# A change to a kernel

A Trainium2 kernel in raw Bass. Each change is traced through the code before it is run; then its result is given, and at the end why.

## The inputs

From the reference program:

~~~python
D_MODEL = 1024
BATCH = 1
SEQ = 512
DEPTH = 2
DEC_BATCH = 8
DEC_SEQ = 1
PAST_LEN = 1024
PAGE_SIZE = 128
DN_HEADS = 4
DN_DK = 128
DN_DV = 128
DN_CONV = 4
DN_CHUNK = 64
DA_HEADS = 4
DA_DH = 64
DA_DV = 2 * DA_DH
FFN_DIM = ((8 * D_MODEL // 3 + 127) // 128) * 128
PLE_DIM = 256
Q_BLOCK = 128
RMS_EPS = 1e-6
DN_QK = DN_HEADS * DN_DK
DN_V = DN_HEADS * DN_DV
DN_CONV_CH = 2 * DN_QK + DN_V
DA_QK = DA_HEADS * 2 * DA_DH
DA_V = DA_HEADS * DA_DV
IN_WIDTHS = (DN_CONV_CH, DN_V, DN_HEADS, DN_HEADS, DA_QK, DA_QK, DA_V, D_MODEL, D_MODEL)
D_IN = DN_CONV_CH + DN_V + 2 * DN_HEADS + 2 * DA_QK + DA_V + 2 * D_MODEL
kernel_name = "hybrid_deltanet_diffattn_macaron_step"
~~~

The reference program's inputs, by name, type and shape:

~~~text
x_prompt: float32 [1, 512, 1024]
x_sample: float32 [8, 1, 1024]
cache_k: float32 [2, 80, 128, 4, 128]
cache_v: float32 [2, 80, 128, 4, 128]
state_delta: float32 [2, 8, 4, 128, 128]
state_conv: float32 [2, 8, 3, 1536]
page_table: int32 [8, 8]
p_prompt: float32 [2, 1, 512, 256]
p_sample: float32 [2, 8, 1, 256]
norm_ffn1: float32 [2, 1024]
ffn1_w1: float32 [2, 1024, 2816]
ffn1_w3: float32 [2, 1024, 2816]
ffn1_w2: float32 [2, 2816, 1024]
norm_mix: float32 [2, 1024]
w_in: float32 [2, 1024, 5640]
dn_conv_w: float32 [2, 4, 1536]
dn_a_log: float32 [2, 4]
dn_dt_bias: float32 [2, 4]
dn_norm: float32 [2, 128]
da_lambda_q1: float32 [2, 64]
da_lambda_k1: float32 [2, 64]
da_lambda_q2: float32 [2, 64]
da_lambda_k2: float32 [2, 64]
da_norm: float32 [2, 128]
w_a: float32 [2, 512, 1024]
w_b: float32 [2, 512, 1024]
w_o: float32 [2, 1024, 1024]
norm_ffn2: float32 [2, 1024]
ffn2_w1: float32 [2, 1024, 2816]
ffn2_w3: float32 [2, 1024, 2816]
ffn2_w2: float32 [2, 2816, 1024]
norm_ple: float32 [2, 1024]
w_ple_gate: float32 [2, 1024, 1024]
w_ple: float32 [2, 256, 1024]
norm_final: float32 [1024]
~~~

## The kernel

This version passes the check below. Parts that the changes do not touch are left out, as marked.

~~~python
import math
from contextlib import ExitStack
import numpy as np
import concourse.bass as bass
from concourse import mybir
ALU = mybir.AluOpType
ACT = mybir.ActivationFunctionType
AXX = mybir.AxisListType.X
F32 = mybir.dt.float32
R32 = mybir.dt.float32r
I32 = mybir.dt.int32
P = 128
D = 1024
KD = D // P
SEQ = 512
NSEQ = 8
T = SEQ + NSEQ
# ... lines 18 to 24 left out
NPAGE = 8
# ... lines 26 to 28 left out
HD = 64
# ... lines 30 to 38 left out
C_ID, C_ONE, C_SLOPE, C_LI, C_OML, C_EPS, NCC = 0, 128, 256, 260, 262, 264, 266
B_UP1, B_IN, B_GATE, B_O, B_UP2, B_PLE, NB = 0, 38, 52, 64, 68, 106, 112
NV = 5 * H
G_GAIN, G_CONV, G_VEC, G_LAM = 0, 76, 172, 174 + 4 * NV
NG = G_LAM + 8 * HD
# ... lines 44 to 56 left out
def core_constants():
# ... lines 58 to 62 left out
    for l in range(DEPTH):
        li = 0.8 - 0.6 * math.exp(-0.3 * l)
        c[:, C_LI + l] = li
# ... lines 66 to 103 left out
class Track:
    def __init__(self, sem, steps, iters, bias):
        self.sem, self.steps, self.iters, self.bias, self.count = sem, steps, iters, bias, 0
# ... lines 107 to 113 left out
    def begin(self, layer, i=0):
        n = len(self.steps)
        return layer * (self.iters * n) + i * n + self.bias
def hybrid_trunk(nc, A, O):
    ctx = ExitStack()
    with ctx:
# ... lines 120 to 133 left out
        X = sb("X", [P, KD, T])
        h_at = top.at
        Hh = sb("Hh", [P, KD, T], R32)
        Hl = sb("Hl", [P, KD, T], R32)
        ring_at = top.at
        raw_at = top.at
        raw = sb("raw", [P, 2, 2048])
        whi_at = top.at
        whi = sb("whi", [P, 2, 2048], R32)
        wlo_at = top.at
        wlo = sb("wlo", [P, 2, 2048], R32)
        CC = sb("CC", [P, NCC])
        R = sb("R", [P, T])
        acc = sb("acc", [P, T])
        par = sb("par", [P, G_LAM])
        gains, convw, bcast = par[:, G_GAIN:G_CONV], par[:, G_CONV:G_VEC], par[:, G_VEC:G_LAM]
        gda = sb("gda", [P, 1])
        nlam = sb("nlam", [P, 1])
        pages = sb("pages", [1, NSEQ * NPAGE], I32)
# ... lines 153 to 156 left out
        ta = sb("ta", [P, 2, T])
# ... lines 158 to 218 left out
        S, Sd, vn = hr.sb("S", [P, 2, H, P]), hr.sb("Sd", [P, H, P]), hr.sb("vn", [P, 2, 2 * P])
# ... lines 220 to 239 left out
        lrow = z.sb("lrow", [P, 8 * HD])
        lpr = z.sb("lpr", [P, 4 * HD])
        lsum = z.sb("lsum", [P, 4])
# ... lines 243 to 247 left out
        ident = CC[:, C_ID:C_ID + P]
        ones = CC[:, C_ONE:C_ONE + P]
        eps = CC[:, C_EPS:C_EPS + 1]
        def sem(name):
            return ctx.enter_context(nc.semaphore(name))
        NE = 102
        NH = 32
        FREE = 2
        raw_ready = [sem("raw_ready0"), sem("raw_ready1")]
        hi_done = sem("hi_done")
        split_done = sem("split_done")
# ... lines 259 to 262 left out
        hh_ready = sem("hh_ready")
        h_ready = sem("h_ready")
        h_free = sem("h_free")
        sq_ready = sem("sq_ready")
        acc_ready = sem("acc_ready")
# ... lines 268 to 271 left out
        ta_ready, silu_done = sem("ta_ready"), sem("silu_done")
        g_ready, gh_done, gl_done = sem("g_ready"), sem("gh_done"), sem("gl_done")
        outs = sem("outs")
        passed = {n: sem(f"passed_{n}") for n in ("sp", "pe", "dve", "act", "pool")}
        NORMS = 4
        def stand(eng, name):
            eng.sem_inc(passed[name], 1)
        def pair(b):
            return ps[:, b:b + 2, 0:HT]
        def halves(t):
            return t.rearrange("p (a c) -> p a c", a=2)
# ... lines 283 to 289 stand in the diff
        cv_ready = sem("cv_ready")
        cv_done = sem("cv_done")
        cm_load, ba_load, sc_load = sem("cm_load"), sem("ba_load"), sem("sc_load")
        tail_out, s_out, kv_out, st_out = (sem(n) for n in ("tail_out", "s_out", "kv_out", "st_out"))
        st_load, p_load = [sem("st_load0"), sem("st_load1")], sem("p_load")
        k_load = [sem(f"k_load{n}") for n in range(4)]
        t_pe = track("t_pe", "ba tok gcum sab")
        t_dve = track("t_dve", "csam ba bt ax g kdx sexp sab")
        t_act = track("t_act", "csam w beta softplus decays asam")
        t_pool = track("t_pool", "w")
        l_act = track("l_act", "sq0 sq1 rt0 rt1", 4)
# ... lines 301 to 333 left out
        p_act = track("p_act", "hi")
        p_dve = track("p_dve", "lo")
# ... lines 336 to 338 left out
        def cache_pages(sp_, cache, L, t):
            s, half = (t % NSEQ, t // NSEQ) if t < 16 else ((t - 16) // 2, t % 2)
            for g in range(4):
                pg = sp_.value_load(pages[0:1, s * NPAGE + half * 4 + g:s * NPAGE + half * 4 + g + 1],
                                    min_val=0, max_val=A["cache_v"].shape[1] - 1)
# ... lines 344 to 348 left out
        def _(sp_):
            def load(L, n, p, src, cols=2048):
                sp_.wait_ge(split_done, L * NB + (n + 1))
                half = cols // 2
                for a0 in (0, half):
                    sp_.dma_start(raw[:, p, a0:a0 + half], src[:, a0:a0 + half]).then_inc(raw_ready[p], 16)
            def dyn(w, L, i):
                return w[L, bass.ds(i, 1)].rearrange("o p c -> p (o c)")
            def ffn(L, nb, up, down, first=0):
                with sp_.Fori(first, KF // 2) as i:
                    for p in range(2):
                        load(L, nb + 2 * i + p, p, dyn(up, L, 2 * i + p))
                with sp_.Fori(0, KD) as i:
                    for hf in range(2):
                        load(L, nb + KF + 2 * i + hf, hf, dyn(down, L, 2 * i + hf), cols=11 * P)
            def seq(L, n0, n1):
                for n in range(n0, n1):
                    load(L, n, n % 2, A["w_in"][L, n - B_IN])
            def state_load(L, b):
                sp_.dma_start(st[b][:, :, :], A["state_delta"][L, 4 * b:4 * b + 4].rearrange("s h k v -> k s h v")
                              ).then_inc(st_load[b], 16)
            def state_store(L, b):
# ... lines 371 to 385 stand in the diff
                sp_.wait_ge(evac, L * NE + (FREE + 30))
                sp_.dma_start(CM[:, :], A["const_mix"]).then_inc(cm_load, 16)
                sp_.dma_start(scin[:, :, :], A["state_conv"][L]).then_inc(sc_load, 16)
                sp_.dma_start(wba[:, :, :], A["w_ba"][L]).then_inc(ba_load, 16)
                seq(L, B_IN + 2, B_IN + 10)
                sp_.wait_ge(t_dve.sem, t_dve.at("csam", L))
                sp_.wait_ge(sc_load, L * 16 + 16)
                sp_.dma_start(O["conv_tail"][L], rawtail[:, :, :]).then_inc(tail_out, 16)
                sp_.dma_start(O["conv_old"][L], scin[:, :, 8:24]).then_inc(tail_out, 16)
                seq(L, B_IN + 10, B_IN + 14)
# ... lines 396 to 401 stand in the diff
                state_load(L, 1)
                sp_.wait_ge(block_done, L * NB + (B_GATE + FREE))
                state_load(L, 0)
                for t in range(2, 4):
                    cache_pages(sp_, A["cache_k"], L, t)
                for t in range(4, 16):
                    sp_.wait_ge(q_pe.sem, q_pe.at(f"k{t - 4}", L))
                    cache_pages(sp_, A["cache_k"], L, t)
                    if t == 12:
                        state_store(L, 0)
                for t in range(16, 32):
                    sp_.wait_ge(q_pe.sem, q_pe.at(f"k{t - 4}" if t < 20 else f"v{t - 20}", L))
                    cache_pages(sp_, A["cache_v"], L, t)
                    if t == 19:
                        state_store(L, 1)
                    if t == 23:
                        sp_.wait_ge(st_out, L * 32 + 32)
                        load(L, B_GATE, 0, A["w_gate"][L, 0])
# ... lines 420 to 424 left out
                load(L, B_GATE + 1, 1, A["w_gate"][L, 1])
                sp_.wait_ge(a_pe.sem, a_pe.at("out3", L))
                sp_.dma_start(PT[:, :, :], A["p"][L]).then_inc(p_load, 16)
                for n in range(2, 8):
                    load(L, B_GATE + n, n % 2, A["w_gate"][L, n])
                for n in range(4):
                    load(L, B_GATE + 8 + n, n % 2, A["w_ab"][L, n])
                for n in range(4):
                    load(L, B_O + n, n % 2, A["w_o"][L, n])
                ffn(L, B_UP2, A["ffn2_up"], A["ffn2_down"])
                for n in range(2):
                    load(L, B_PLE + n, n, A["w_ple"][L, n], cols=1024)
                for n in range(4):
                    load(L, B_PLE + 2 + n, n % 2, A["w_ple_gate"][L, n])
                if L + 1 < DEPTH:
                    for p in range(2):
                        load(L, NB + p, p, A["ffn1_up"][L + 1, p])
# ... lines 442 to 475 left out
        def _(pe):
            def product(slot, cols, ks, ms, rh, rl, bank, starts=True, stops=True, before=None, k0=0, at=0, done=block_done, each=None):
                for k in range(ks):
                    if before:
                        before(k)
                    if each and k:
                        last.then_inc(each, 1)
                    for m in range(ms):
                        o = at + k * cols + m * P
                        h, l = whi[:, slot, o:o + P], wlo[:, slot, o:o + P]
                        for n, (w, x) in enumerate(((h, rh), (h, rl), (l, rh))):
                            for c in range(2):
                                last = nc.tensor.matmul(ps[:, bank + 2 * m + c, 0:HT], w,
                                                        x[:, k0 + k, c * HT:(c + 1) * HT],
                                                        start=starts and k == 0 and n == 0,
                                                        stop=stops and k == ks - 1 and n == 2)
                last.then_inc(done, 1)
            def split_ready(L, n):
                pe.wait_ge(split_done, L * NB + n + (FREE + 1))
            def banks_ready(L, u):
                pe.wait_ge(evac, L * NE + u + 1)
            def h_wait(L, nj):
                def wait(k):
                    pe.wait_ge(h_ready, L * NH + (FREE + KD * nj + k + 1))
                    if k == KD - 1:
                        norm_sum(L, nj)
                return wait
            def block8(L, n, u, p, nj, k=KD, rh=Hh, rl=Hl, before=None, k0=0):
                split_ready(L, n)
                banks_ready(L, u)
                if p == 1 and nj is not None:
                    pe.wait_ge(rt_ready, L * NORMS + (nj + 1))
                product(p, 256, k, 2, rh, rl, 4 * p, before=before, k0=k0)
            def block_low(L, n, u, i, mid=None):
                split_ready(L, n)
                for m in range(2):
                    if m == 0:
                        if i % 8:
                            pe.wait_ge(half_evac, L * 16 + i)
                        else:
                            banks_ready(L, u)
                    elif i:
                        pe.wait_ge(evac, L * NE + u + FREE)
                    for k in range(KD):
                        o = k * 256 + m * P
                        h, l = whi[:, n % 2, o:o + P], wlo[:, n % 2, o:o + P]
                        if n == B_GATE and m == 0:
                            pe.wait_ge(hl_done, L * KD + k + 1)
                        for t, (w, x) in enumerate(((h, Hh), (h, Hl), (l, Hh))):
                            for c in range(2):
                                last = nc.tensor.matmul(ps[:, 2 * m + c, 0:HT], w, x[:, k, c * HT:(c + 1) * HT],
                                                        start=k == 0 and t == 0, stop=k == KD - 1 and t == 2)
                    last.then_inc(block_done if m else half_done, 1)
                    if m == 0 and mid:
                        mid()
            def norm_sum(L, nj):
                pe.wait_ge(acc_ready, L * NH + KD * (nj + 1))
# ... lines 533 to 540 stand in the diff
                with pe.Fori(1, KF // 2) as i:
                    for p in range(2):
                        block8(L, nb + 2 * i + p, ub + 2 * i + p, p, nj)
                with pe.Fori(0, KD // 2) as i:
                    for j in range(4):
                        m, hf = j // 2, j % 2
                        split_ready(L, nb + KF + 4 * i + j)
                        if hf == 0:
                            banks_ready(L, ub + KF + 2 * i + m)
                        pe.wait_ge(gl_done, L * 2 * KF + (hid * KF + 11 * (hf + 1) + FREE))
                        product(hf, P, 11, 1, Gh, Gl, 4 * m, starts=hf == 0, stops=hf == 1, k0=11 * hf)
            def tr(out, in_, rows=P):
                return nc.tensor.transpose(out, in_, CC[0:rows, C_ID:C_ID + rows])
# ... lines 554 to 560 stand in the diff
                with pe.Fori(1, 3) as i:
                    for p in range(2):
                        block8(L, 38 + 2 * i + p, 30 + 2 * i + p, p, 1)
                def l2_sum(i, p):
                    pe.wait_ge(l_act.sem, l_act.at(f"sq{p}", L, i))
                    if i or p:
                        pe.wait_ge(l_act.sem, l_act.at("rt0", L, i) if p else l_act.at("rt1", L, i - 1))
                    else:
                        pe.wait_ge(t_dve.sem, t_dve.at("ba", L))
                    for c in range(2):
# ... lines 571 to 576 left out
                pe.wait_ge(evac, L * NE + (37 + FREE))
                for k in range(KD):
                    for n, (w, x) in enumerate(((wbah, Hh), (wbah, Hl), (wbal, Hh))):
# ... lines 580 to 606 left out
                nc.tensor.matmul(ps[:, 6, 128:192], CC[0:NSEQ, C_ONE:C_ONE + P], sexp[:, :, :, :].rearrange("p a s h -> p (a s h)"),
# ... lines 608 to 636 left out
                def tokens(p):
                    k = 2 * (p % 2)
                    if p < 2:
                        banks_ready(L, 45)
# ... lines 641 to 840 left out
                for l in levels:
# ... lines 842 to 847 left out
                    elif l == 4:
# ... lines 849 to 858 left out
                    elif l == 2:
                        state_outer(0, 2)
                    elif l == 3:
# ... lines 862 to 869 left out
                for i in range(NI + 2):
# ... lines 871 to 889 left out
                    elif i >= NI:
# ... lines 891 to 913 left out
                pe.wait_ge(evac, L * NE + (52 + FREE))
                for i in range(4):
                    n, u = B_GATE + 8 + i, 52 + 2 * i
                    split_ready(L, n)
                    for j in range(2):
                        banks_ready(L, u + j)
                        if j and i == 0:
                            pe.wait_ge(n_dve.sem, n_dve.at("yl7", L))
                        product(n % 2, 256, 4, 2, Yh, Yl, 4 * j, k0=4 * j, at=1024 * j, done=block_done if j else a_done)
                for i in range(4):
                    block8(L, B_O + i, 60 + i, i % 2, None, rh=Mh, rl=Ml,
                           before=(lambda k: pe.wait_ge(g_dve.sem, g_dve.at(f"l{k // 2}", L))) if i == 0 else None)
                ffn(L, B_UP2, 64, 2, 1)
                pe.wait_ge(p_dve.sem, p_dve.at("lo", L))
                stand(pe, "pe")
                for i in range(4):
                    if i % 2 == 0:
                        split_ready(L, B_PLE + i // 2)
                    banks_ready(L, 94 + i)
                    product(i // 2, 512, 2, 2, PTh, PTl, 4 * (i % 2), at=256 * (i % 2), done=block_done if i % 2 else a_done)
                banks_ready(L, 99)
                norm_sum(L, 3)
                for i in range(4):
                    split_ready(L, B_PLE + 2 + i)
                    banks_ready(L, 98 + i)
                    if i == 1:
                        pe.wait_ge(rt_ready, L * NORMS + 4)
                    product(i % 2, 256, KD, 2, Hh, Hl, 4 * (i % 2), each=h_free if i == 3 and L + 1 < DEPTH else None)
            norm_sum(DEPTH - 1, 4)
        def split_chunk_act(act, L, nj, m, par, ready):
            ready()
            act.wait_ge(h_ready, L * NH + KD * nj + m + 1)
            nc.scalar.activation(ta[:, par, :], Xc(m), ACT.Square).then_inc(sq_ready, 1)
            nc.scalar.activation(col(Hh, m), Xc(m), ACT.Copy, scale=gain(L, nj, m)).then_inc(hh_ready, 1)
        def split_chunk_dve(dve, L, nj, m, par):
            dve.drain()
            dve.wait_ge(sq_ready, L * NH + KD * nj + m + 1)
            nc.vector.tensor_tensor(acc[:, :], acc[:, :], ta[:, par, :], ALU.add).then_inc(acc_ready, 1)
            dve.wait_ge(hh_ready, L * NH + KD * nj + m + 1)
            nc.vector.scalar_tensor_tensor(out=col(Hl, m), in0=Xc(m), scalar=gain(L, nj, m), in1=col(Hh, m).bitcast(F32),
                                           op0=ALU.mult, op1=ALU.subtract).then_inc(h_ready, 1)
        def col(t, m):
            return t[:, bass.ds(m, 1), :].rearrange("p o t -> p (o t)")
        def Xc(m):
            return col(X, m)
        def at_s(x, s):
            return x[:, :, bass.ds(s, 1)].rearrange("p h o -> p (h o)")
        def gain(L, nj, m):
            return gains[:, bass.ds((L * NORMS + nj) * KD + m, 1)]
        @block.scalar
        def _(act):
            def A_(out, in_, func, **kw):
                return nc.scalar.activation(out, in_, func, **kw)
            def hi(L, n, p, i_half, cols=2048):
                act.wait_ge(block_done, L * NB + n + 1)
                act.wait_ge(raw_ready[p], L * (NB // 2 * 32) + i_half * 32 + 32)
                A_(whi[:, p, 0:cols], raw[:, p, 0:cols], ACT.Copy).then_inc(hi_done, 1)
            def norm_root(L, nj):
                act.wait_ge(sum_ready, L * NORMS + (nj + 1))
                A_(halves(R[:, :]), pair(6), ACT.Sqrt, scale=1.0 / D, bias=eps).then_inc(rt_ready, 1)
            def x_ready(L, u):
                return lambda: act.wait_ge(evac, L * NE + u + (FREE + 1))
            def ffn(L, nb, ub, nj, hid):
                with act.Fori(0, KF // 2) as i:
                    for p in range(2):
                        m = 2 * i + p
                        hi(L, nb + m + 2, p, i + (nb // 2 + 1))
                        act.wait_ge(ta_ready, L * 2 * KF + m + (hid * KF + 1))
                        A_(ta[:, p, :], ta[:, p, :], ACT.Silu).then_inc(silu_done, 1)
                        act.wait_ge(g_ready, L * 2 * KF + m + (hid * KF + 1))
                        A_(col(Gh, m), tb[:, p, :], ACT.Copy).then_inc(gh_done, 1)
                with act.Fori(0, KD // 2 - 1) as i:
                    for j in range(4):
                        hi(L, nb + KF + 4 * i + j + 2, j % 2, 2 * i + (nb // 2 + 11 + j // 2 + 1), cols=11 * P)
                        if j % 2:
                            m = 2 * i + j // 2
                            split_chunk_act(act, L, nj + 1, m, j // 2, x_ready(L, ub + KF + m))
                if hid:
                    act.wait_ge(p_load, L * 16 + 16)
                    A_(PTh[:, :, :], PT[:, :, :], ACT.Copy).then_inc(p_act.sem, 1)
                for j in range(3):
                    hi(L, nb + KF + 14 + j, j % 2, nb // 2 + 18 + j // 2, cols=11 * P if j < 2 else 1024 if hid else 2048)
                    if j == 1:
                        split_chunk_act(act, L, nj + 1, KD - 2, 0, x_ready(L, ub + KF + KD - 2))
                split_chunk_act(act, L, nj + 1, KD - 1, 1, x_ready(L, ub + KF + KD - 1))
                hi(L, nb + KF + 17, 1, nb // 2 + 19, cols=1024 if hid else 2048)
                if hid:
# ... lines 1001 to 1015 stand in the diff
                    for p in range(2):
                        hi(L, 40 + 2 * i + p, p, i + 20)
                        for q in range(2):
                            act.wait_ge(cv_ready, L * NCONV + (4 * i + 2 * p + q) + 1)
                            A_(U[:, bass.ds(4 * i + 2 * p + q, 1), 0:SEQ].rearrange("p o t -> p (o t)"), ta[:, q, 0:SEQ],
                               ACT.Silu).then_inc(cv_done, 1)
                act.wait_ge(t_dve.sem, t_dve.at("csam", L))
                A_(U[:, 0:NCONV, SEQ:T], csam[:, :, :], ACT.Silu).then_inc(t_act.on("csam", L), 1)
                act.wait_ge(ba_load, L * 16 + 16)
                A_(wbah[:, :, :], wba[:, :, :], ACT.Copy).then_inc(t_act.on("w", L), 1)
                def l2_squares(i):
                    for p in range(2):
                        if i:
                            act.wait_ge(l_pe.sem, l_pe.at(f"sum{p}", L, i - 1))
                        A_(tb[:, p, :], U[:, i + 4 * p, :], ACT.Square).then_inc(l_act.sem, 1)
                def l2_root(i, p):
# ... lines 1032 to 1034 left out
                    A_(halves(ta[:, p, :]), pair(4), ACT.Sqrt, bias=eps).then_inc(l_act.sem, 1)
                act.drain()
                l2_squares(0)
                hi(L, 46, 0, 23)
                hi(L, 47, 1, 23)
                l2_root(0, 0)
                hi(L, 48, 0, 24)
# ... lines 1042 to 1048 left out
                A_(sp[:, :, :], sp[:, :, :], ACT.Exp, scale=-1.0)
# ... lines 1050 to 1052 left out
                hi(L, 49, 1, 24)
# ... lines 1054 to 1056 left out
                hi(L, 50, 0, 25)
# ... lines 1058 to 1065 left out
                hi(L, 51, 1, 25)
# ... lines 1067 to 1079 left out
                def values(p):
                    act.wait_ge(d_pe.sem, d_pe.at(f"vt{p}", L))
                    A_(Vt[:, p, :], ps[:, 1 + 2 * (p % 2), :], ACT.Copy).then_inc(d_act.on(f"vt{p}", L), 1)
                def first(G):
                    act.wait_ge(d_pe.sem, d_pe.at(f"u0{G}", L))
                    A_(Ui[:, G, :], ps[:, UB[G], :], ACT.Copy).then_inc(d_act.on(f"u0{G}", L), 1)
                def level_w(l, G):
                    act.wait_ge(d_pe.sem, d_pe.at(f"w{l}{G}", L))
                    A_(W[:, G, :], ps[:, WB[G], :], ACT.Copy).then_inc(d_act.on(f"w{l}{G}", L), 1)
                def level_u(l, G):
                    act.wait_ge(d_pe.sem, d_pe.at(f"u{l}{G}", L))
                    A_(Ui[:, G, :], ps[:, UB[G], :], ACT.Copy).then_inc(d_act.on(f"u{l}{G}", L), 1)
                def att_tok(h):
# ... lines 1093 to 1095 left out
                    A_(vtok[:, h % 2, :], ps[:, 6, :], ACT.Copy).then_inc(a_act.on(f"vt{h}", L), 1)
                def att_exp(h, q):
                    n = (q + 1) * P
                    act.wait_ge(a_dve.sem, a_dve.at(f"max{h}{q}", L))
                    for m in range(2):
                        last = A_(sc[:, q % 2, m, 0:n], sc[:, q % 2, m, 0:n], ACT.Exp, scale=SCALE, bias=nm[:, q % 2, m:m + 1],
                                  accum_out=sm[:, q % 2, m:m + 1])
                    last.then_inc(a_act.on(f"exp{h}{q}", L), 1)
                def att_tr(h, q):
                    act.wait_ge(a_pe.sem, a_pe.at(f"at{h}{q}", L))
                    A_(aT[:, 0:q + 1, q * P:(q + 1) * P], ps[:, 6, 0:(q + 1) * P].rearrange("p (t c) -> p t c", c=P), ACT.Copy
                       ).then_inc(a_act.on(f"at{h}{q}", L), 1)
                def att_out(h):
                    act.wait_ge(a_pe.sem, a_pe.at(f"out{h}", L))
                    A_(U[:, U_Q + h, 0:SEQ], ps[:, 7, :], ACT.Copy).then_inc(a_act.on(f"out{h}", L), 1)
                def scan_out(p):
                    act.wait_ge(d_pe.sem, d_pe.at(f"o{p}", L))
                    A_(U[:, 8:12, p * P:(p + 1) * P].rearrange("p (a r) c -> p r a c", r=2),
                       ps[:, 1:3, 256:512].rearrange("p r (a c) -> p r a c", a=2), ACT.Copy).then_inc(d_act.on(f"o{p}", L), 1)
                def normal(m):
                    A_(Hh[:, m, :], X[:, m, :], ACT.Copy, scale=gain(L, 1, m)).then_inc(hg_done, 1)
# ... lines 1117 to 1134 left out
                A_(Es[:, :], Es[:, :], ACT.Exp, scale=SCALE, bias=nms[:, 0:1], accum_out=ls[:, 0:1])
                A_(eo[:, :], own[:, :], ACT.Exp, scale=SCALE, bias=nms[:, 0:1]).then_inc(q_act.on("exp", L), 1)
# ... lines 1137 to 1139 left out
                for i in range(NI + 2):
# ... lines 1141 to 1152 left out
                    elif i == NI:
                        for m in range(3, 6):
                            normal(m)
                    else:
# ... lines 1157 to 1159 left out
                        hi(L, B_GATE, 0, 26)
                att_out(H - 1)
                act.wait_ge(q_pe.sem, q_pe.at("v15", L))
                A_(Osb[:, :], ps[:, 3, :], ACT.Copy).then_inc(q_act.on("os", L), 1)
                hi(L, B_GATE + 1, 1, 26)
                act.wait_ge(s_dve.sem, s_dve.at("o13", L))
                def head_square(k):
# ... lines 1167 to 1170 left out
                    A_(tb[:, k % 2, :], U[:, 8 + k if k < 4 else U_Q + k - 4, :], ACT.Square).then_inc(n_act.on(f"sq{k}", L), 1)
                    if k < 4:
                        A_(U[:, U_Z + k, :], U[:, U_Z + k, :], ACT.Silu)
                def head_root(k):
# ... lines 1175 to 1177 left out
                    A_(halves(ta[:, k % 2, :]), pair(4 + 2 * (k % 2)), ACT.Sqrt, scale=1.0 / P, bias=eps).then_inc(n_act.on(f"rt{k}", L), 1)
                def head_high(k):
                    act.wait_ge(n_dve.sem, n_dve.at(f"y{k}", L))
                    A_(Yh[:, k, :], U[:, 8 + k if k < 4 else U_Q + k - 4, :], ACT.Copy).then_inc(n_act.on(f"yh{k}", L), 1)
                head_square(0)
                for j in range(8):
# ... lines 1184 to 1186 left out
                    hi(L, B_GATE + 2 + j, j % 2, 27 + j // 2)
                    act.wait_ge(evac, L * NE + (44 + j) + (FREE + 1))
# ... lines 1189 to 1191 left out
                for i in range(4):
                    hi(L, B_GATE + 10 + i, i % 2, 31 + i // 2)
                    act.wait_ge(g_dve.sem, g_dve.at(f"m{i}", L))
                    A_(Mh[:, 2 * i:2 * i + 2, :], sg[:, 0, 2 * i:2 * i + 2, :], ACT.Copy).then_inc(g_act.on(f"h{i}", L), 1)
                for i in range(4):
                    hi(L, B_O + 2 + i, i % 2, B_O // 2 + 1 + i // 2)
                    for q in range(2):
                        split_chunk_act(act, L, 2, 2 * i + q, q, x_ready(L, 60 + i))
                norm_root(L, 2)
                ffn(L, B_UP2, 64, 2, 1)
                for i in range(4):
                    if i < 2 or L + 1 < DEPTH:
                        hi(L, B_PLE + 4 + i, i % 2, B_PLE // 2 + 2 + i // 2)
                    if i == 3 and L + 1 < DEPTH:
                        for m in range(KD - 2):
                            act.wait_ge(h_free, L * (KD - 1) + m + 1)
                            A_(Hh[:, m, :], X[:, m, :], ACT.Copy, scale=gain(L, 4, m)).then_inc(hh_ready, 1)
                    act.wait_ge(evac, L * NE + (98 + i) + (FREE + 1))
                    A_(pg[:, i % 2, :, :], pg[:, i % 2, :, :], ACT.Sigmoid).then_inc(e_act.sem, 1)
                    act.wait_ge(e_dve.sem, e_dve.at("x", L, i))
                    for q in range(2):
                        A_(ta[:, q, :], Xc(2 * i + q), ACT.Square).then_inc(sq_ready, 1)
                if L + 1 < DEPTH:
                    for m in range(KD - 2, KD):
                        A_(Hh[:, m, :], X[:, m, :], ACT.Copy, scale=gain(L, 4, m)).then_inc(hh_ready, 1)
                norm_root(L, 4)
        @block.gpsimd
        def _(pool):
            for s_, v in ((split_done, FREE), (block_done, FREE), (evac, FREE), (h_ready, FREE), (gl_done, FREE), (cv_done, 2)):
                pool.sem_inc(s_, v)
            def lo(L, n, p, cols=2048):
                pool.wait_ge(hi_done, L * NB + n + 1)
                nc.gpsimd.tensor_tensor(wlo[:, p, 0:cols], raw[:, p, 0:cols], whi[:, p, 0:cols].bitcast(F32), ALU.subtract
                                        ).then_inc(split_done, 1)
            def blocks(L, n0, pairs, cols=2048):
                with pool.Fori(0, pairs) as i:
                    for p in range(2):
                        lo(L, n0 + 2 * i + p, p, cols)
            def ffn(L, nb, hid):
                with pool.Fori(0, KF // 2) as i:
                    for p in range(2):
                        lo(L, nb + 2 + 2 * i + p, p)
# ... lines 1234 to 1240 stand in the diff
                blocks(L, 24, 7, cols=11 * P)
                blocks(L, 38, 4)
                pool.wait_ge(t_act.sem, t_act.at("w", L))
                nc.gpsimd.tensor_tensor(wbal[:, :, :], wba[:, :, :], wbah[:, :, :].bitcast(F32), ALU.subtract
                                        ).then_inc(t_pool.sem, 1)
                blocks(L, 46, 3)
                def mask(l, G):
                    if l:
                        if l > 1:
                            pool.wait_ge(d_pe.sem, d_pe.at(f"w{l - 2}{G}" if l > 2 else f"t0{G}", L))
# ... lines 1251 to 1275 left out
                lo(L, B_GATE, 0)
                pool.wait_ge(q_pe.sem, q_pe.at("v15", L))
                for n in range(B_GATE + 1, B_UP2 + 2):
                    lo(L, n, n % 2)
# ... lines 1280 to 1284 left out
        def _(dve):
            V = nc.vector
            def TT(out, a_, b_, op):
                return V.tensor_tensor(out, a_, b_, op)
            def done(L, n):
                dve.wait_ge(block_done, L * NB + n + (FREE + 1))
            def norm_rec(L, nj):
                dve.wait_ge(rt_ready, L * NORMS + (nj + 1))
                V.reciprocal(R[:, :], R[:, :])
                V.memset(acc[:, :], 0.0)
                dve.drain()
            def ffn(L, nb, ub, nj, hid):
                with dve.Fori(0, KF // 2) as i:
                    for p in range(2):
# ... lines 1299 to 1301 left out
                        TT(halves(ta[:, p, :]), pair(4 * p), halves(R[:, :]), ALU.mult).then_inc(ta_ready, 1)
# ... lines 1303 to 1305 left out
                        TT(tb[:, p, :], tb[:, p, :], ta[:, p, :], ALU.mult).then_inc(g_ready, 1)
                def down(i):
                    for p in range(2):
                        m = 2 * i + p
                        done(L, nb + KF + 1 + 4 * i + 2 * p)
                        V.scalar_tensor_tensor(out=halves(Xc(m)), in0=pair(4 * p), scalar=0.5, in1=halves(Xc(m)),
                                               op0=ALU.mult, op1=ALU.add).then_inc(evac, 1)
                        split_chunk_dve(dve, L, nj + 1, m, p)
                with dve.Fori(0, KD // 2 - 1) as i:
                    down(i)
                if hid:
                    dve.wait_ge(p_act.sem, p_act.at("hi", L))
                    TT(PTl[:, :, :], PT[:, :, :], PTh[:, :, :].bitcast(F32), ALU.subtract).then_inc(p_dve.sem, 1)
                down(KD // 2 - 1)
                if not hid:
                    norm_rec(L, nj + 1)
            def to_u(L, n, c, p):
                done(L, n)
# ... lines 1324 to 1342 stand in the diff
                    for p in range(2):
                        c0 = 4 * i + 2 * p
                        to_u(L, 38 + 2 * i + p, c0, p)
                        dve.drain()
                        def tap(j, c):
                            return convw[:, bass.ds(L * (CONV * NCONV) + (j * NCONV) + c, 1)]
                        for j in (3, 2, 1, 0):
                            o = 3 - j
                            for q in range(2):
                                u = col(U, c0 + q)
                                if j == 3:
                                    V.tensor_copy(rawtail[:, bass.ds(c0 + q, 1), :].rearrange("p o t -> p (o t)"), u[:, SEQ - 3:T])
                                    dve.wait_ge(cv_done, L * NCONV + c0 + (q + 1))
                                    V.tensor_scalar(ta[:, q, 0:SEQ], u[:, 0:SEQ], tap(j, c0 + q), None, ALU.mult)
                                else:
                                    last = V.scalar_tensor_tensor(out=ta[:, q, o:SEQ], in0=u[:, 0:SEQ - o], scalar=tap(j, c0 + q),
                                                                  in1=ta[:, q, o:SEQ], op0=ALU.mult, op1=ALU.add)
# ... lines 1360 to 1371 left out
                def rowb(o):
                    return bcast[:, 2 + (DEPTH * o + L) * NV:2 + (DEPTH * o + L + 1) * NV].rearrange("p (t h) -> p t h", h=H)
# ... lines 1374 to 1376 left out
                def l2_norms(i):
                    for p in range(2):
                        dve.wait_ge(l_act.sem, l_act.at(f"rt{p}", L, i))
                        V.reciprocal(ta[:, p, :], ta[:, p, :])
                        dve.drain()
                        V.scalar_tensor_tensor(out=U[:, i + 4 * p, :], in0=U[:, i + 4 * p, :], scalar=1.0 if p else P ** -0.5,
                                               in1=ta[:, p, :], op0=ALU.mult, op1=ALU.mult).then_inc(l_dve.sem, 1)
# ... lines 1384 to 1388 left out
                for j in range(3):
                    TT(ctmp[:, :, :], scin[:, :, j * NSEQ:(j + 1) * NSEQ], taps(j), ALU.mult)
                    dve.drain()
                    last = TT(csam[:, :, :], csam[:, :, :], ctmp[:, :, :], ALU.add)
# ... lines 1393 to 1406 left out
                TT(ax[:, :, :], bt[:, 1, :, :], rowb(1), ALU.add).then_inc(t_dve.on("ax", L), 1)
# ... lines 1408 to 1412 left out
                TT(gg[:, :, :], gg[:, :, :], sp[:, :, :], ALU.add)
# ... lines 1414 to 1416 left out
                V.tensor_tensor(gda[:, :], gains[:, 74 + L:75 + L], CC[:, C_OML + L:C_OML + L + 1], ALU.mult)
                V.tensor_scalar(nlam[:, :], bcast[:, L:L + 1], -1.0, None, ALU.mult)
# ... lines 1419 to 1424 left out
                TT(kdx[:, :, :], ps[:, 7, 16:32].rearrange("p (c h) -> p c h", h=H), gcs[:, :, :], ALU.subtract
# ... lines 1426 to 1429 left out
                id8 = CC[0:NSEQ, C_ID:C_ID + NSEQ].unsqueeze(2).broadcast_to([NSEQ, NSEQ, H])
# ... lines 1431 to 1472 left out
                def state_new(b):
# ... lines 1474 to 1481 left out
                    TT(ucol[:, :, :], dv[:, 4 * b:4 * b + 4, :], ucol[:, :, :], ALU.subtract).then_inc(s_dve.on(f"u{b}", L), 1)
# ... lines 1483 to 1485 left out
                    TT(U[:, 8:12, SEQ + 4 * b:SEQ + 4 * b + 4], ocol[:, :, :].rearrange("p s h -> p h s"), aq[:, :, 0:4], ALU.add)
# ... lines 1487 to 1491 left out
                def state_add(b, s):
# ... lines 1493 to 1495 left out
                    TT(st[b][:, s, :], st[b][:, s, :], ps[:, 3, :], ALU.add).then_inc(s_dve.on(f"o{b}{s}", L), 1)
# ... lines 1497 to 1509 left out
                def scores(half):
                    dve.wait_ge(q_pe.sem, q_pe.at(f"k{8 * half + 7}", L))
                    last = TT(Es[:, half * SEQ:(half + 1) * SEQ], CM[:, M_BIAS + half * SEQ:M_BIAS + (half + 1) * SEQ], ps[:, 6, :], ALU.add)
# ... lines 1513 to 1521 left out
                def coefs():
                    dve.wait_ge(q_act.sem, q_act.at("exp", L))
                    TT(ls[:, :], ls[:, :], eo[:, :], ALU.add)
                    V.scalar_tensor_tensor(out=cf[:, :], in0=CM[:, M_MAP + 1:M_MAP + 2], scalar=nlam[:, 0:1],
                                           in1=CM[:, M_MAP:M_MAP + 1], op0=ALU.mult, op1=ALU.add)
# ... lines 1527 to 1540 left out
                def att_max(h, q):
# ... lines 1542 to 1545 left out
                    elif h:
                        dve.wait_ge(a_pe.sem, a_pe.at(f"at{h - 1}{q + 2}", L))
                    for m in range(2):
                        V.scalar_tensor_tensor(out=sc[:, q % 2, m, 0:n], in0=CM[:, M_DIST + SEQ - n:M_DIST + SEQ],
                                               scalar=CC[:, C_SLOPE + h:C_SLOPE + h + 1],
                                               in1=ps[:, 4 + m, 0:n], op0=ALU.mult, op1=ALU.add)
# ... lines 1552 to 1555 left out
                def att_probs(h, q):
# ... lines 1557 to 1563 left out
                    V.scalar_tensor_tensor(out=sc[:, j, 0, 0:n], in0=sc[:, j, 1, 0:n], scalar=rc[:, j, 1:2], in1=sc[:, j, 0, 0:n],
                                           op0=ALU.mult, op1=ALU.add).then_inc(a_dve.on(f"attn{h}{q}", L), 1)
# ... lines 1566 to 1570 left out
                def scan_state(n):
# ... lines 1572 to 1575 left out
                    if n:
                        last = TT(new, sd, ds, ALU.add)
# ... lines 1578 to 1610 left out
                for l in levels:
                    if l == 2:
                        state_add(0, 0)
                    elif l == 3:
                        state_add(0, 2)
                    elif l == 4:
# ... lines 1617 to 1621 left out
                    elif l == 2:
                        state_add(0, 1)
                    elif l == 3:
                        state_add(0, 3)
                        scores(0)
                    elif l == 4:
# ... lines 1628 to 1640 left out
                for i in range(NI + 1):
# ... lines 1642 to 1652 left out
                    elif i == 2:
                        prob_mask()
                for m in range(KD):
# ... lines 1656 to 1658 left out
                    V.scalar_tensor_tensor(out=Hl[:, m, :], in0=X[:, m, :], scalar=gain(L, 1, m), in1=Hh[:, m, :].bitcast(F32),
                                           op0=ALU.mult, op1=ALU.subtract).then_inc(hl_done, 1)
# ... lines 1661 to 1663 left out
                TT(U[:, U_Q:U_Q + 4, SEQ:T], aq[:, :, :], ps[:, 3, 0:32].rearrange("p (h s) -> p h s", h=H), ALU.add
# ... lines 1665 to 1676 left out
                def head_norm(k):
                    y = U[:, 8 + k if k < 4 else U_Q + k - 4, :]
                    dve.wait_ge(n_act.sem, n_act.at(f"rt{k}", L))
                    V.reciprocal(ta[:, k % 2, :], ta[:, k % 2, :])
                    dve.drain()
                    last = V.scalar_tensor_tensor(out=y, in0=y, scalar=gains[:, 72 + L:73 + L] if k < 4 else gda[:, 0:1],
                                                  in1=ta[:, k % 2, :], op0=ALU.mult, op1=ALU.mult)
# ... lines 1684 to 1687 left out
                def head_low(k):
                    y = U[:, 8 + k if k < 4 else U_Q + k - 4, :]
                    dve.wait_ge(n_act.sem, n_act.at(f"yh{k}", L))
                    TT(Yl[:, k, :], y, Yh[:, k, :].bitcast(F32), ALU.subtract).then_inc(n_dve.on(f"yl{k}", L), 1)
# ... lines 1692 to 1698 left out
                for i in range(4):
# ... lines 1700 to 1711 left out
                    TT(x, x, sg[:, 1, 2 * i:2 * i + 2, :], ALU.add).then_inc(g_dve.on(f"m{i}", L), 1)
                    dve.wait_ge(g_act.sem, g_act.at(f"h{i}", L))
                    TT(Ml[:, 2 * i:2 * i + 2, :], x, Mh[:, 2 * i:2 * i + 2, :].bitcast(F32), ALU.subtract
                       ).then_inc(g_dve.on(f"l{i}", L), 1)
                for i in range(4):
                    done(L, B_O + i)
                    for q in range(2):
                        m = 2 * i + q
                        last = TT(halves(Xc(m)), pair(4 * (i % 2) + 2 * q), halves(Xc(m)), ALU.add)
                    last.then_inc(evac, 1)
                    for q in range(2):
                        split_chunk_dve(dve, L, 2, 2 * i + q, q)
                norm_rec(L, 2)
# ... lines 1725 to 1733 left out
                norm_rec(L, 3)
                def low(m):
                    dve.wait_ge(hh_ready, L * NH + KD * 4 + m + 1)
                    V.scalar_tensor_tensor(out=Hl[:, m, :], in0=X[:, m, :], scalar=gain(L, 4, m), in1=Hh[:, m, :].bitcast(F32),
                                           op0=ALU.mult, op1=ALU.subtract).then_inc(h_ready, 1)
                for i in range(4):
# ... lines 1740 to 1749 left out
                    TT(X[:, 2 * i:2 * i + 2, :], X[:, 2 * i:2 * i + 2, :], pg[:, i % 2, :, :], ALU.add).then_inc(e_dve.sem, 1)
                    dve.drain()
                    for q in range(2):
                        dve.wait_ge(sq_ready, L * NH + KD * 4 + 2 * i + (q + 1))
                        TT(acc[:, :], acc[:, :], ta[:, q, :], ALU.add).then_inc(acc_ready, 1)
# ... lines 1755 to 1758 left out
                norm_rec(L, 4)
            for m in range(KD):
                V.scalar_tensor_tensor(out=yT[:, m, :], in0=X[:, m, :], scalar=gains[:, 64 + m:65 + m], in1=R[:, :],
                                       op0=ALU.mult, op1=ALU.mult).then_inc(y_ready, 1)
_CONST = dict(const_core=core_constants, const_mix=mixer_constants)
# ... lines 1764 to 1777 left out
def layout(a):
# ... lines 1779 to 1790 left out
    o["par"] = np.concatenate([g.T, conv.T, np.zeros((P, 2), np.float32), gate, lam], 1)
# ... lines 1792 to 1806 left out
    for n in ("state_delta", "page_table"):
# ... lines 1808 to 1835 left out
~~~

## The check

Each version is built for the chip and then run in the instruction-level simulator with its race detector on. The run must end, and the outputs must be finite and agree with the reference within bounds. A version can fail by a data race, a semaphore race, a deadlock, NaN or inf, wrong values, a read of memory that it has not written, or a refusal by the build. The simulator fills memory that was never written with NaN and refuses most reads of bytes that still belong to an earlier tile.

## Change 1, to the kernel above

~~~diff
--- before.py
+++ after.py
@@ -283,7 +283,8 @@
         def track(name, steps, iters=1, bias=0):
             return Track(sem(name), steps.split(), iters, bias)
         levels = range(1, LV)
-        loads = sem("loads")
+        loads, late_loads = sem("loads"), sem("late_loads")
+        first_hi, first_lo = sem("first_hi"), sem("first_lo")
         x_load = [sem(f"x_load{n}") for n in range(4)]
         start_dve, start_act = sem("start_dve"), sem("start_act")
         y_ready = sem("y_ready")
@@ -371,15 +372,17 @@
                 sp_.wait_ge(s_dve.sem, s_dve.at(f"o{b}3", L))
                 sp_.dma_start(O["delta_sample"][L, 4 * b:4 * b + 4].rearrange("s h k v -> k s h v"), st[b][:, :, :]
                               ).then_inc(st_out, 16)
-            for n in range(4):
+            def x_in(n):
                 sp_.dma_start(X[:, 2 * n:2 * n + 2, :], A["x"][:, 2 * n:2 * n + 2, :]).then_inc(x_load[n], 16)
-                if n == 0:
-                    sp_.dma_start(par[:, :], A["par"][:, 0:G_LAM]).then_inc(loads, 16)
-                    sp_.dma_start(CC[:, :], A["const_core"]).then_inc(loads, 16)
-                    sp_.dma_start(lrow[:, :], A["par"][:, G_LAM:NG]).then_inc(loads, 16)
-                    load(0, 0, 0, A["ffn1_up"][0, 0])
-            sp_.dma_start(pages[:, :], A["page_table"].rearrange("(o s) g -> o (s g)", o=1)).then_inc(loads, 16)
+            load(0, 0, 0, A["ffn1_up"][0, 0])
+            x_in(0)
+            sp_.dma_start(par[:, :], A["par"][:, 0:G_LAM]).then_inc(loads, 16)
+            for n in range(1, 4):
+                x_in(n)
+            sp_.dma_start(CC[:, :], A["const_core"]).then_inc(loads, 16)
             load(0, 1, 1, A["ffn1_up"][0, 1])
+            sp_.dma_start(lrow[:, :], A["par"][:, G_LAM:NG]).then_inc(late_loads, 16)
+            sp_.dma_start(pages[:, :], A["page_table"].rearrange("(o s) g -> o (s g)", o=1)).then_inc(late_loads, 16)
             for L in range(DEPTH):
                 ffn(L, 0, A["ffn1_up"], A["ffn1_down"], first=1)
                 seq(L, B_IN, B_IN + 2)
@@ -396,6 +399,8 @@
                 sp_.wait_ge(evac, L * NE + 42 + FREE)
                 sp_.dma_start(O["kv"][L], U[:, U_K:U_K + 2 * H, :]).then_inc(kv_out, 16)
                 sp_.wait_ge(block_done, L * NB + (B_GATE - 1 + FREE))
+                if L == 0:
+                    sp_.wait_ge(late_loads, 32)
                 for t in range(2):
                     cache_pages(sp_, A["cache_k"], L, t)
                 sp_.wait_ge(split_done, L * NB + (B_GATE - 1 + FREE))
@@ -533,8 +538,18 @@
                 for c in range(2):
                     last = nc.tensor.matmul(ps[:, 6 + c, 0:HT], ones, acc[:, c * HT:(c + 1) * HT], start=True, stop=True)
                 last.then_inc(sum_ready, 1)
+            def begin(k):
+                if k == 0:
+                    pe.wait_ge(first_lo, 1)
+                elif k == KD // 2:
+                    split_ready(0, 0)
+                h_wait(0, 0)(k)
             def first_pair(L, n, u, nj):
-                block8(L, n, u, 0, nj, before=h_wait(L, nj))
+                if L == 0 and n == 0:
+                    banks_ready(L, u)
+                    product(0, 256, KD, 2, Hh, Hl, 0, before=begin)
+                else:
+                    block8(L, n, u, 0, nj, before=h_wait(L, nj))
                 block8(L, n + 1, u + 1, 1, nj)
             def ffn(L, nb, ub, nj, hid):
                 first_pair(L, nb, ub, nj)
@@ -554,7 +569,7 @@
             def turned(b, where, in_, rows=P):
                 out = ps[part(b), where[0], where[1]]
                 return nc.tensor.matmul(out, in_, CC[0:rows, C_ID:C_ID + rows], start=True, stop=True)
-            pe.wait_ge(loads, 16 * 4)
+            pe.wait_ge(loads, 16 * 2)
             for L in range(DEPTH):
                 ffn(L, 0, 0, 0, 0)
                 first_pair(L, 38, 30, 1)
@@ -1001,15 +1016,20 @@
                     for p in range(2):
                         hi(L, B_PLE + 2 + p, p, B_PLE // 2 + 1)
                 norm_root(L, nj + 1)
-            act.wait_ge(loads, 16 * 4)
+            act.wait_ge(raw_ready[0], 32)
+            A_(whi[:, 0, 0:1024], raw[:, 0, 0:1024], ACT.Copy).then_inc(first_hi, 1)
+            act.wait_ge(x_load[0], 16)
+            act.wait_ge(loads, 16 * 2)
+            A_(Hh[:, 0, :], X[:, 0, :], ACT.Copy, scale=gain(0, 0, 0)).then_inc(hh_ready, 1)
+            A_(whi[:, 0, 1024:2048], raw[:, 0, 1024:2048], ACT.Copy).then_inc(hi_done, 1)
+            A_(ta[:, 0, :], X[:, 0, :], ACT.Square).then_inc(sq_ready, 1)
+            for m in range(1, KD):
+                split_chunk_act(act, 0, 0, m, m % 2, lambda: act.wait_ge(x_load[m // 2], 16))
+            hi(0, 1, 1, 0)
+            norm_root(0, 0)
             A_(bcast[:, 2:2 + DEPTH * NV], bcast[:, 2:2 + DEPTH * NV], ACT.Exp)
             act.wait_ge(start_dve, 1)
             A_(lsum[:, :], lsum[:, :], ACT.Exp).then_inc(start_act, 1)
-            hi(0, 0, 0, 0)
-            for m in range(KD):
-                split_chunk_act(act, 0, 0, m, m % 2, lambda: act.wait_ge(x_load[m // 2], 16))
-            hi(0, 1, 1, 0)
-            norm_root(0, 0)
             for L in range(DEPTH):
                 ffn(L, 0, 0, 0, 0)
                 with act.Fori(0, 3) as i:
@@ -1234,7 +1254,7 @@
                         pool.wait_ge(gh_done, L * 2 * KF + 2 * i + (hid * KF + p + 1))
                         nc.gpsimd.tensor_tensor(col(Gl, 2 * i + p), tb[:, p, :], col(Gh, 2 * i + p).bitcast(F32), ALU.subtract
                                                 ).then_inc(gl_done, 1)
-            lo(0, 0, 0)
+            pool.wait_ge(split_done, FREE + 1)
             lo(0, 1, 1)
             for L in range(DEPTH):
                 ffn(L, 0, 0)
@@ -1324,19 +1344,29 @@
                 for q in range(2):
                     last = TT(halves(col(U, c + q)), pair(4 * p + 2 * q), halves(R[:, :]), ALU.mult)
                 last.then_inc(evac, 1)
-            dve.wait_ge(loads, 16 * 4)
             V.memset(acc[:, :], 0.0)
+            dve.wait_ge(first_hi, 1)
+            TT(wlo[:, 0, 0:1024], raw[:, 0, 0:1024], whi[:, 0, 0:1024].bitcast(F32), ALU.subtract).then_inc(first_lo, 1)
+            dve.wait_ge(loads, 16 * 2)
+            dve.wait_ge(hh_ready, 1)
+            V.scalar_tensor_tensor(out=Hl[:, 0, :], in0=X[:, 0, :], scalar=gain(0, 0, 0), in1=Hh[:, 0, :].bitcast(F32),
+                                   op0=ALU.mult, op1=ALU.subtract).then_inc(h_ready, 1)
+            dve.wait_ge(hi_done, 1)
+            TT(wlo[:, 0, 1024:2048], raw[:, 0, 1024:2048], whi[:, 0, 1024:2048].bitcast(F32), ALU.subtract).then_inc(split_done, 1)
+            dve.drain()
+            dve.wait_ge(sq_ready, 1)
+            TT(acc[:, :], acc[:, :], ta[:, 0, :], ALU.add).then_inc(acc_ready, 1)
+            for m in range(1, KD):
+                split_chunk_dve(dve, 0, 0, m, m % 2)
+            norm_rec(0, 0)
+            dve.wait_ge(late_loads, 32)
             TT(lpr[:, :], lrow[:, 0:4 * HD], lrow[:, 4 * HD:8 * HD], ALU.mult)
             dve.drain()
             V.reduce_sum(lsum[:, :], lpr[:, :].rearrange("p (a c) -> p a c", c=HD), AXX).then_inc(start_dve, 1)
-            for m in range(KD):
-                split_chunk_dve(dve, 0, 0, m, m % 2)
-                if m == 0:
-                    dve.wait_ge(start_act, 1)
-                    TT(bcast[:, 0:2], lsum[:, 0:2], lsum[:, 2:4], ALU.subtract)
-                    dve.drain()
-                    TT(bcast[:, 0:2], bcast[:, 0:2], CC[:, C_LI:C_LI + 2], ALU.add)
-            norm_rec(0, 0)
+            dve.wait_ge(start_act, 1)
+            TT(bcast[:, 0:2], lsum[:, 0:2], lsum[:, 2:4], ALU.subtract)
+            dve.drain()
+            TT(bcast[:, 0:2], bcast[:, 0:2], CC[:, C_LI:C_LI + 2], ALU.add)
             for L in range(DEPTH):
                 ffn(L, 0, 0, 0, 0)
                 with dve.Fori(0, 3) as i:
~~~

### Trace

1. The hunks, in order.
 - Semaphores: `late_loads`, `first_hi`, `first_lo` are new.
 - SP start: block 0 weights go first, then `x_in(0)`, `par`, the rest of X, `CC`, block 1 weights; `lrow` and `pages` now increment `late_loads`.
 - SP, layer 0: `late_loads` is waited for before `cache_pages`.
 - PE: `begin(k)` replaces the single `split_ready` for block 0; banks 0-3 are written.
 - PE: `loads` is awaited at 32 rather than 64.
 - ACT start: `whi` slot 0 is made in two halves, chunk 0 of `Hh` and `ta[:, 0, :]` are written inline, chunks 1 to 7 use `split_chunk_act`, and the `bcast`/`lsum` exponentials move behind `norm_root(0, 0)`.
 - Pool: `lo(0, 0, 0)` becomes a wait on `split_done`.
 - DVE start: both halves of `wlo` slot 0 and chunk 0 of `Hl` inline, then the `acc` add, then chunks 1 to 7, then the lambda arithmetic.

2. Do the load counts fit? `loads` gets 16 from `par` and 16 from `CC`, so `16 * 2` needs both in full. `late_loads` gets 16 from `lrow` and 16 from `pages`, and both waits ask for 32. The Trainium skill's page on DMA says only the full increment shows that the data landed; each wait asks for the full sum of its semaphore, so neither can pass early. Closed.

3. Who writes `pages` before `value_load`? Layer 0 passes `sp_.wait_ge(late_loads, 32)` before `for t in range(2): cache_pages(...)`, and layer 1 comes later on the same engine. `lrow` is read by `TT(lpr[:, :], lrow...)` after `dve.wait_ge(late_loads, 32)`. Where `z` places `lrow`, `lpr` and `lsum` is left out, so their overlap with other buffers cannot be judged.

4. Weights of block 0. `load(0, 0, 0, ...)` waits for `split_done` >= 1, met by Pool's `FREE` = 2, and brings `raw_ready[0]` to 32. ACT waits for 32, writes `whi[:, 0, 0:1024]` and increments `first_hi`. DVE waits for that, writes `wlo[:, 0, 0:1024]` and increments `first_lo`. PE at k = 0 waits for `first_lo` 1; k = 0..3 use columns 0 to 1023 (k * 256 + m * 128 + 127, at most 1023). At k = 4 the offset is 1024 and `split_ready(0, 0)` waits for 0 + 0 + 3 = 3. That value comes from DVE's second `TT`, itself behind `hi_done` 1. Both halves close.

5. Can `split_done` be counted wrongly with a second incrementing engine? Pool adds 2, SP waits for 1 before its first load, and the chain `raw_ready`, `hi_done` leads to DVE's increment, so it follows Pool's. It gives 3. Pool waits for `FREE + 1` = 3, then `lo(0, 1, 1)` gives 4. SP's `load` for block 2 waits for 3, after DVE has read all of `raw` slot 0. Closed by `pool.wait_ge(split_done, FREE + 1)`.

6. Chunk 0 of H. ACT waits for `x_load[0]` and `loads`, writes `Hh[:, 0, :]`, `hh_ready` = 1. DVE waits for `hh_ready` 1, writes `Hl[:, 0, :]`, and `h_ready` rises by 1 to FREE + 1 = 3. PE's `h_wait` at k = 0 asks for 2 + 0 + 0 + 1 = 3. X, gain and both H halves are covered for PE.

7. The chunk buffers `ta`. Parity is `m % 2`, so chunk 0 and chunk 2 both use `ta[:, 0, :]`. What frees that slot? In `split_chunk_act` it is `act.wait_ge(h_ready, L * NH + KD * nj + m + 1)`. At L = 0, nj = 0: m = 1 asks for 2 (met by FREE), m = 2 asks for 3, m = 3 asks for 4, m = 7 asks for 8.
 In `split_chunk_dve` the add that reads `ta[:, par, :]` is issued before the `Hl` instruction that increments `h_ready`, so for chunks handled there the increment follows the read.

8. Does the inline chunk 0 keep that order? On DVE the new lines run: `V.scalar_tensor_tensor(out=Hl[:, 0, :], ...).then_inc(h_ready, 1)`, then `dve.wait_ge(hi_done, 1)`, the second `wlo` half, `dve.drain()`, `dve.wait_ge(sq_ready, 1)`, and only then `TT(acc[:, :], acc[:, :], ta[:, 0, :], ALU.add)`. The order is reversed: `h_ready` is 3 before `ta[:, 0, :]` has been read.

9. Is something else holding ACT back at m = 2? Its waits by then are `x_load[0]`, `loads`, `h_ready` 2 and `x_load[0]` again for m = 1, then `x_load[1]` and `h_ready` 3 for m = 2. None comes from the `acc` add, whose increment is `acc_ready`, awaited only by PE. The 3 consists of Pool's 2 and DVE's chunk 0 increment; chunk 1's increment would make 4. So ACT's `nc.scalar.activation(ta[:, par, :], Xc(m), ACT.Square)` for chunk 2 writes `ta[:, 0, :]` with no order against DVE's read for chunk 0. DVE still has a 1024-column subtract and a drain in front of that read, so the gap is not merely formal. The suspicion holds: a write-after-read race.

10. Does m = 3 repeat it? It asks for 4, given by chunk 1's `Hl`, which follows chunk 1's read of `ta[:, 1, :]`. Only slot 0 at m = 2 is exposed.

11. `h_ready` has one more change: chunk 0 no longer waits for `h_ready` 1, so DVE's first increment is not plainly ordered after Pool's `sem_inc(h_ready, 2)`, the fourth in Pool's list. Can a wait be met wrongly? DVE's 1 alone meets neither 2 nor 3; the wait for 2 always needs Pool's increment, and 3 needs both. No wait passes early, though a strict detector might remark on it.

12. The moved lambda work. ACT's `bcast[:, 2:...]` exponential precedes the `lsum` one, which increments `start_act`; DVE waits for it before later `rowb` reads. `start_dve` precedes `start_act`, and DVE reaches `norm_rec(0, 0)` without needing either, so no cycle arises: PE's `norm_sum` needs `acc_ready` 8, from the eight adds. Closed.

13. Weighing: the weight halves, load counts and deferred lambda work hold. The unordered pair on `ta[:, 0, :]` exists on every schedule, because no wait links chunk 0's add to chunk 2's square; it is met in the first instructions. The `h_ready` increment order is a lesser possibility. The forecast is a data race between ACT's Square for chunk 2 and DVE's accumulate for chunk 0.

Verdict before the run: it fails with a data race (chance of passing: 4 in 100).

### Result

The version failed with a data race.

~~~text
RaceCondition: Single-core race (core 0)
WRITE(ta_64) without proper synchronization with prior op WRITE(ta_64) which is Activation instruction #4, but this WRITE is only synchronized with Activation instructions through #2.
Prior Instruction I-17021 : ACT Activation out=[dt.float32@ta_64_set:[[1040, 128], [1, 520]]] in=[dt.float32@X_49_set:[[4160, 128], [1, 520]], 0, 1, 0] func=ActivationFunctionType.Square  update:S[sq_ready]++1
Current Instruction I-17028 : ACT Activation wait:S[h_ready]>=3 out=[dt.float32@ta_64_set:[[1040, 128], [1, 520]]] in=[dt.float32@X_49_set+1040:[[4160, 128], [1, 520]], 0, 1, 0] func=ActivationFunctionType.Square  update:S[sq_ready]++1
~~~

## Trying a fix

Steps 8 and 9 found it: `h_ready` >= 3 reaches Activation #2 (`Hh`), not #4, chunk 0's Square. ACT needs `acc_ready` 1 at m = 2, leaving `Hl` early. Step 11's unordered Pool increment is a separate doubt; the dropped wait for `h_ready` 1 returns as well.

~~~diff
--- before.py
+++ after.py
@@ -1021,8 +1021,11 @@
             act.wait_ge(x_load[0], 16)
             act.wait_ge(loads, 16 * 2)
+            act.wait_ge(h_ready, 1)
             A_(Hh[:, 0, :], X[:, 0, :], ACT.Copy, scale=gain(0, 0, 0)).then_inc(hh_ready, 1)
             A_(whi[:, 0, 1024:2048], raw[:, 0, 1024:2048], ACT.Copy).then_inc(hi_done, 1)
             A_(ta[:, 0, :], X[:, 0, :], ACT.Square).then_inc(sq_ready, 1)
             for m in range(1, KD):
+                if m == 2:
+                    act.wait_ge(acc_ready, 1)
                 split_chunk_act(act, 0, 0, m, m % 2, lambda: act.wait_ge(x_load[m // 2], 16))
             hi(0, 1, 1, 0)
~~~

Chunk 0's add waits for its Square and gives `acc_ready` 1, so chunk 2's Square follows both. The add needs nothing from ACT's later instructions, so no cycle forms. The wait for `h_ready` 1 puts Pool's increment of 2 before DVE's through `hh_ready`. The counts stay as they were. The remaining risk is the left-out placement of `lrow`, `lpr` and `lsum`, which are now used later. Chance of passing: 82 in 100.

The patched version passed the check.

The run confirms that the patched version passes; it was not run on a chip. The wait for `acc_ready` 1 supplies the order that the message found missing. `act.wait_ge(h_ready, 1)` answers a separate question. By value, the waits for 2 and 3 already need Pool's increment. But without the added wait, DVE's first increment, which ACT's wait for 2 need not count, is ordered neither after that wait nor after Pool's increment; with it, DVE's increment follows Pool's.

## Why change 1 failed

A semaphore value proves only what its increments were issued behind. Before the change, `split_chunk_dve` put the `sq_ready` wait and the `acc` add ahead of the `h_ready` increment, so `h_ready` 3 covered chunk 0's Square and DVE's read of `ta[:, 0, :]`. The add's own increment, `acc_ready`, still follows both, which makes 1 the value to wait for.

On a chip. This kernel was not run on a chip.

The trace in hindsight. The forecast was right, and steps 7 to 9 decided it. The message names the write-write pair; the trace named the write against DVE's read, the same missing order seen from its other access. The passing run supports steps 2, 4 to 6 and 12 for the simulator. It cannot judge the detector's view in step 11, because the patched version adds a wait there; the arithmetic of that step stands. Step 3 left the placement of `lrow`, `lpr` and `lsum` open for want of lines, and the run met no fault there. Step 9's list of ACT's waits leaves out `act.wait_ge(raw_ready[0], 32)`, which does not order the add, so its conclusion stands.

To carry over, for the check. When one trip of a shared helper is written out inline with its increments reordered, recheck every later wait on each moved increment: here `h_ready` also served to free a `ta` slot, and lost that meaning once it preceded the slot's reader.
